# A change to a kernel

A Trainium2 kernel in raw Bass. Each change is traced through the code before it is run; then its result is given, and at the end why.

## The inputs

From the reference program:

~~~python
D_MODEL = 1024
BATCH = 1
SEQ = 512
DEPTH = 2
F32 = jnp.float32
N_MIXERS = 4
N_META = 16
EXPAND = 2
D_INNER = EXPAND * D_MODEL
RMS_EPS = 1e-6
LN_EPS = 1e-5
ROPE_THETA = 10000.0
Q_BLOCK = 128
HY_SHORT = 3
HY_EMB = 33
HY_BANDS = (HY_EMB - 1) // 2
HY_HIDDEN = 64
HY_SHORT_DECAY_PCT = 0.3
HY_LONG_DECAY_PCT = 1.5
HY_DECAY_TARGET = 1e-2
HY_FILTER_EPS = 1e-6
DA_HEAD_DIM = 64
DA_V_DIM = 2 * DA_HEAD_DIM
DA_HEADS = D_INNER // DA_V_DIM
DA_QK = DA_HEADS * 2 * DA_HEAD_DIM
DA_NORM_EPS = 1e-5
GDN_HEAD_DIM = 128
GDN_V_HEADS = D_INNER // GDN_HEAD_DIM
GDN_K_HEADS = GDN_V_HEADS // 2
GDN_QK = GDN_K_HEADS * GDN_HEAD_DIM
GDN_SHORT = 3
GDN_CHUNK = 64
CF_WIDTH = 31
N_A = (DEPTH + 3) // N_MIXERS
N_B = (DEPTH + 2) // N_MIXERS
N_C = (DEPTH + 1) // N_MIXERS
N_D = DEPTH // N_MIXERS
DEPTH_2 = 1
HEAD_DIM = 64
NEG_INF = -1e30
Q_BLOCK_2 = 64
A_HEADS = 8
IDX_HEADS = 8
IDX_DIM = 32
DSA_TOPK_MAX = 256
B_HEADS = 8
B_KV_HEADS = 2
B_GROUP = B_HEADS // B_KV_HEADS
CMP_LEN = 32
def setup_inputs(seed=0):
    out = dict(first_inputs(seed))
    for name, value in second_inputs(seed + 1).items():
        if name != "x":
            out[name + "_2"] = value
    return out
def setup_inputs(seed=0):
    import zlib
    import numpy as np
    out = dict(_drawn_inputs(seed))
    spreads = {}
    factors = {'hy_f_b1': 8.0,
     'hy_f_b2': 6.544,
     'hy_f_b3': 5.294,
     'hy_f_freq': 6.596,
     'da_subln': 3.635,
     'norm_mix_2': 4.785,
     'pe_k_2': 8.0,
     'w1_k_2': 2.672,
     'w2_k_2': 2.895,
     'pe_v_2': 3.696,
     'norm_ffn_2': 2.826,
     'b_group_2': 5.207,
     'b_expert_2': 6.355,
     'norm_final_2': 2.825}
    for name, (base, spread) in spreads.items():
        noise = np.random.default_rng([zlib.crc32(name.encode()), seed]).standard_normal(out[name].shape)
        drawn = base * np.exp(spread * noise) if base else spread * noise
        out[name] = jnp.asarray(drawn.astype(out[name].dtype))
    for name, factor in factors.items():
        out[name] = (out[name] * factor).astype(out[name].dtype)
    return out
~~~

## The kernel

This version passes the check below. Parts that the changes do not touch are left out, as marked.

~~~python
import math
import numpy as np
import concourse.bass as bass
from concourse import mybir
from contextlib import ExitStack
F32 = mybir.dt.float32
F32R = mybir.dt.float32r
I32 = mybir.dt.int32
U32 = mybir.dt.uint32
ALU = mybir.AluOpType
ACT = mybir.ActivationFunctionType
AX = mybir.AxisListType
T = 528
L = 512
# ... lines 15 to 30 left out
    def mark(self, name, *event):
        return self.step(name, event, 1)
# ... lines 33 to 45 left out
    def wait_ge(self, name, *event):
        self.until(name, self.signals.reached(name, event))
    def own(self, name):
        self.until(name, self.signals.counts.get(name, 0))
# ... lines 50 to 54 left out
    def then_inc(self, handle, by):
        return self
# ... lines 57 to 62 left out
def mm3(e, out, l, r, start, stop):
    e.matmul(out, lhsT=l[0], rhs=r[0], start=start, stop=False)
    e.matmul(out, lhsT=l[0], rhs=r[1], start=False, stop=False)
    return e.matmul(out, lhsT=l[1], rhs=r[0], start=False, stop=stop)
def hi_part(e, hi, src, scale=1.0):
    return e.activation(hi, src, ACT.Copy, bias=0.0, scale=scale)
def lo_part(e, lo, src, hi):
    return e.tensor_tensor(lo, src, hi.bitcast(F32), ALU.subtract)
# ... lines 71 to 89 left out
def build(nc, stack, I, C, out):
    S = Signals()
    mark, land = S.mark, S.land
    def sb(name, shape, dt, at):
        return nc.alloc_sbuf_tensor_at(name, shape, dt, offset=at, align_bytes=16)
# ... lines 95 to 234 left out
    def scalar_weights(e, w, last):
        for i in each_chunk("scalar", last):
# ... lines 237 to 259 left out
            hi_part(e, split_of(i)[0], raw_of(i)).then_inc(*mark("w.hi", i))
    def lo_weights(e, w, engine, last):
        for i in each_chunk(engine, last):
            if lo_by(i)[0] == f"w.lo.{engine}":
# ... lines 264 to 269 left out
                lo_part(e, lo, raw_of(i), hi).then_inc(*mark(*lo_by(i)))
    at = RING + 8192 * 7
# ... lines 272 to 281 left out
    vec = sb("vec", [128, VECN], F32, at + 1536)
    at = (at + 1536 + 4 * VECN + 24 + 31) // 32 * 32
# ... lines 284 to 311 left out
    def sync_inputs(e, w):
        e.dma_start(xin[4][0:16, :], I["meta"]).then_inc(*land("x0"))
# ... lines 314 to 362 left out
    def scalar_inputs(e, w):
        w.wait_ge("in.pool", "ident")
        hi_part(e, identr[:], ident[:]).then_inc(*mark("in.act", "identr"))
# ... lines 366 to 378 left out
            e.tensor_copy(vec[:, 128 * b:128 * b + n], vectors_at(b)).then_inc(*mark("in.vec", "vec"))
# ... lines 380 to 420 left out
    def scalar_norm0(e, w):
# ... lines 422 to 426 left out
        for k in range(8):
            w.wait_ge("n0.vec", "scaled", k)
            hi_part(e, halves(hn_h[:, k, :]), scaled_in(k)).then_inc(*mark("n0.act", "hi", k))
# ... lines 430 to 441 left out
    def vector_norm0(e, w):
        vector_scaled(e, w, 0)
        vector_scaled(e, w, 1)
        for k in range(8):
            w.wait_ge("n0.act", "hi", k)
            lo_part(e, halves(hn_l[:, k, :]), scaled_in(k), halves(hn_h[:, k, :])).then_inc(*mark("n0.vec", "lo", k))
# ... lines 448 to 501 left out
    def tensor_hyena(e, w):
        for kind, x, step in HY:
# ... lines 504 to 519 left out
            for k in range(8):
                normed(w, k)
                for i in range(2):
                    a, b = 264 * i, 264 * i + 264
                    t = mm3(e, pr[:, i, 0:264], (wh[:, k, c], wl[:, k, c]), (hn_h[:, k, a:b], hn_l[:, k, a:b]), k == 0, k == 7)
# ... lines 525 to 534 left out
    def scalar_hyena(e, w):
        last = first["hyo", 0] - 1
        for kind, x, step in HY:
            pr = pairs[step % 4]
            w.wait_ge("in.vec", "mb")
            if kind == "net":
                w.wait_ge("hy.vec", "angle", x)
                act(e, hid0[:, 0:530], fa[:], ACT.Sin).then_inc(*mark("hy.act", "net", x))
                if x == 2:
                    first_norm_over(w)
                    w.wait_ge("hy.act", "net", 2)
                    for hi, src in hdn_pieces(slice(0, 64)):
                        hi_part(e, hi, src).then_inc(*mark("hy.act", "hdn"))
# ... lines 548 to 577 left out
            e.scalar_tensor_tensor(x, y, -c, x, ALU.mult, ALU.add).then_inc(*mark("vec"))
# ... lines 579 to 583 left out
    def vector_hyena(e, w):
        last = first["hyo", 0] - 1
        for kind, x, step in HY:
# ... lines 587 to 602 left out
            if x == (5, 1, 0):
                w.wait_ge("hy.act", "hdn")
                for (hi, src), (lo, _) in zip(hdn_pieces(slice(0, 64)), hdn_pieces(slice(64, 128))):
                    lo_part(e, lo, src, hi).then_inc(*mark("hy.vec", "hdn"))
# ... lines 607 to 627 left out
        for kind, x, step in HY:
# ... lines 629 to 762 left out
    def scalar_w4(e, w, c):
# ... lines 764 to 766 left out
        hi_part(e, w4h[:], w4s[:]).then_inc(*mark("cv.act", "w4", c))
    def gpsimd_w4(e, w, c):
        w.wait_ge("cv.act", "w4", c)
        lo_part(e, w4l[0:64], w4s[0:64], w4h[0:64]).then_inc(*mark("cv.pool", "w4", c))
# ... lines 771 to 876 left out
    def scalar_turned(e, w, c):
# ... lines 878 to 882 left out
        for i, n in enumerate(TILE):
            hi_part(e, (vTh[i] if i < 2 else vTx)[0:n], vb[i][0:n, :].rearrange("p (m c) -> p m c", m=2)).then_inc(*mark("cv.act", "vT", c, i))
    def scalar_sums(e, w, c):
        for i, n in enumerate(TILE):
# ... lines 887 to 889 left out
            hi_part(e, (flh[i] if i < 2 else flx)[0:n], fsum[0:n, i]).then_inc(*mark("cv.act", "fl", c, i))
    def vector_turned(e, w, c):
        if c:
            w.wait_ge("cv.pe", "freq", c - 1, 4)
        for i in range(3):
# ... lines 895 to 897 left out
            lo_part(e, lo[:], src.rearrange("p (m c) -> p m c", m=2), hi[:]).then_inc(*mark("cv.vec", "vT", c, i))
    def vector_sums(e, w, c, i):
        hi, lo, src = (flh[i], fll[i], fsum[:, i]) if i < 2 else (flx[0:9], flx[0:9], fsum[0:9, i])
        w.wait_ge("cv.act", "fl", c, i)
        lo_part(e, lo[:], src, hi[:]).then_inc(*mark("cv.vec", "fl", c, i))
    def tensor_freq(e, w, c, z, part):
# ... lines 904 to 920 left out
        for slot in range(2):
# ... lines 922 to 925 left out
            for t, ((tiles, left_), kind) in enumerate(terms):
                for i in range(2):
                    w.wait_ge("cv.vec", name, c, i)
                    mm3(e, out, tiles[i], (h[i][:, kind, :], l[i][:, kind, :]), t == 0 and i == 0, False)
# ... lines 930 to 942 left out
    def scalar_product(e, w, c, z):
# ... lines 944 to 953 left out
        hi_part(e, Y_h[0:n, z], rr[(c + z) % 2][0:n]).then_inc(*mark("cv.act", "Y", c, z))
# ... lines 955 to 975 left out
    def gpsimd_freq(e, w, c, z):
        w.wait_ge("cv.act", "Y", c, z)
        if z < 4:
# ... lines 979 to 981 left out
            lo_part(e, Y_l[:, z], rr[(c + z) % 2][:], Y_h[:, z]).then_inc(*mark("cv.pool", "Y", c, z))
        else:
            lo_part(e, Y_h[0:17, 4], rr[(c + z) % 2][0:17], Y_h[0:17, 4]).then_inc(*mark("cv.pool", "Y", c, z))
    def tensor_back(e, w, c, h):
# ... lines 986 to 990 left out
        for z in range(4):
            par, f = divmod(z, 2)
            w.wait_ge("cv.pool", "Y", c, z)
            for b, slot, m in ((bs, par, (0, 5)[par]), (bd, 1 - par, (1, 4)[par])):
                mm3(e, b[:, 0:266], (Y_h[:, z, slot, cc], Y_l[:, z, slot, cc]), (mats_h[:, m, f, :], mats_l[:, m, f, :]), z == 0, False)
# ... lines 996 to 1014 left out
    def scalar_out(e, w, c, h):
        w.wait_ge("cv.vec" if c == 7 else "cv.pool", "y", c, h)
        hi_part(e, yh[:, 2 * c + h, :], y_of(c, h)).then_inc(*mark("cv.act", "y", c, h))
# ... lines 1018 to 1036 left out
    def gpsimd_back(e, w, c, h):
# ... lines 1038 to 1043 left out
        lo_part(e, yl[:, ch, :], y_s, yh[:, ch, :]).then_inc(*mark("cv.pool", "yl", c, h))
# ... lines 1045 to 1071 left out
    def scalar_conv(e, w):
        hyena_over(w)
        scalar_w4(e, w, 0)
        def matrix(m):
            w.wait_ge("m")
            hi_part(e, mats_h[:, m], raw_matrix(m)).then_inc(*mark("cv.act", "mats", m))
        matrix(0)
        matrix(1)
        hi_part(e, tl_x[:], tl_raw[:]).then_inc(*mark("cv.act", "tl"))
# ... lines 1081 to 1090 left out
        for k in range(2):
            hi_part(e, lf[k][:, :, 0:2], lf_raw[:, k, :, 0:2]).then_inc(*mark("cv.act", "lf"))
            hi_part(e, lf[k][:, :, 4], lf_raw[:, k, :, 2]).then_inc(*mark("cv.act", "lf"))
        hi_part(e, lb_x[:], lb_raw[:]).then_inc(*mark("cv.act", "lb"))
# ... lines 1095 to 1115 left out
    def vector_conv(e, w):
        hyena_over(w)
        def matrix(m):
            w.wait_ge("cv.act", "mats", m)
            lo_part(e, mats_l[:, m], raw_matrix(m), mats_h[:, m]).then_inc(*mark("cv.vec", "mats", m))
# ... lines 1121 to 1126 left out
        lo_part(e, tl_x[32:41], tl_raw[32:41], tl_x[32:41]).then_inc(*mark("cv.vec", "tl"))
# ... lines 1128 to 1142 left out
        for k in range(2):
            lo_part(e, lf[k][:, :, 2:4], lf_raw[:, k, :, 0:2], lf[k][:, :, 0:2]).then_inc(*mark("cv.vec", "lf"))
            x = lf[k][32:41, :, 4]
            lo_part(e, x, lf_raw[32:41, k, :, 2], x).then_inc(*mark("cv.vec", "lf"))
        w.wait_ge("cv.act", "lb")
        lo_part(e, lb_x[32:49], lb_raw[32:49], lb_x[32:49]).then_inc(*mark("cv.vec", "lb"))
# ... lines 1149 to 1182 left out
    def gpsimd_conv(e, w):
        hyena_over(w)
        def matrix(m):
            w.wait_ge("cv.act", "mats", m)
            lo_part(e, mats_l[:, m], raw_matrix(m), mats_h[:, m]).then_inc(*mark("cv.pool", "mats", m))
# ... lines 1188 to 1230 left out
    rt1, rt2 = stat[:, 24:29], stat[:, 32:37]
# ... lines 1232 to 1260 left out
    def tensor_hyo(e, w):
# ... lines 1262 to 1265 left out
        for m in range(8):
# ... lines 1267 to 1271 left out
            for i in range(2):
# ... lines 1273 to 1275 left out
                for k in range(16):
# ... lines 1277 to 1283 left out
                    t = mm3(e, out_half(m, i), (wh[:, k, :], wl[:, k, :]), (yh[:, k, c], yl[:, k, c]), k == 0, k == 15)
# ... lines 1285 to 1345 left out
                vector_tile(e, w, m, i)
        vector_root(e, w, 0)
    def gpsimd_hyo(e, w):
        conv_over(w)
        for m in range(8):
            lo_weights(e, w, "pool", first["hyo", m] + 1 if m < 7 else first["da", 0, 2])
    def vector_low(e, w, z, k):
        c = slice(*HALF[z])
        w.wait_ge("n1.act", "hi", z, k)
        e.scalar_tensor_tensor(hn_l[:, k, c], hT[:, k, c], V["pre1"][:, k:k + 1], hn_h[:, k, c].bitcast(F32), ALU.mult,
                               ALU.subtract).then_inc(*mark("n1.vec", "lo", z, k))
    def vector_step(e, w, z, k):
        c = slice(*HALF[z])
        if z:
            w.wait_ge("hyo.act", "r")
        else:
            w.wait_ge("hyo.pe", "r", 0)
        w.wait_ge("hyo.vec", "evicted", k, z)
        e.tensor_tensor(oT[:, k, c], oT[:, k, c], r1[:, c] if z else bank[7][:, 0:272], ALU.mult).then_inc(*mark("n1.vec", "scaled", z, k))
        w.wait_ge("n1.vec", "scaled", z, k)
        w.wait_ge("keep", "back")
        e.tensor_tensor(hT[:, k, c], hT[:, k, c], oT[:, k, c], ALU.add).then_inc(*mark("n1.vec", "h", z, k))
        if k:
            vector_low(e, w, z, k - 1)
    def scalar_step(e, w, z, k):
        c = slice(*HALF[z])
        w.wait_ge("n1.vec", "h", z, k)
        hi_part(e, hn_h[:, k, c], hT[:, k, c], V["pre1"][:, k:k + 1]).then_inc(*mark("n1.act", "hi", z, k))
        w.wait_ge("w.done", first["hyo", 7])
        act(e, sq8[:, k, c], hT[:, k, c], ACT.Square).then_inc(*mark("n1.act", "sq", z, k))
    og = sb("og", [128, 16, L], F32, A)
    at = A + 32768
    qk_h, qk_l, vt_h, vt_l, zb = [], [], [], [], []
    for i in range(2):
        qk_h.append(sb(f"qk_h{i}", [128, L + T], F32R, at))
        qk_l.append(sb(f"qk_l{i}", [128, L + T], F32R, at + 4160))
        vt_h.append(sb(f"vt_h{i}", [128, 5, 128], F32R, at + 8320))
        vt_l.append(sb(f"vt_l{i}", [128, 5, 128], F32R, at + 10880))
        zb.append(sb(f"zb{i}", [128, L], F32, at + 13440))
# ... lines 1385 to 1392 stand in the diff
    qr1, qs1 = (sb(n, [128, T], F32, at + 5504 + 2112 * i) for i, n in enumerate(("qr1", "qs1")))
    at += 5504 + 4224 + 256
    rrb = sb("rrb", [128, T], F32, at)
    tz = sb("tz", [128, 256], F32, at + 2112)
    at += 2112 + 1024
    assert at <= TOP
    spare = [RING + 8192 * i + 4096 for i in range(7)]
    cs_t, sn_t, qr0, qs0, p1a, p1b, ov = (sb(f"sp{i}", [128, T], F32, s) for i, s in enumerate(spare))
    p1 = [p1a, p1b]
    sc = [ps[:, 2 + 2 * m:4 + 2 * m, :] for m in range(2)]
    tbank, mbank, pbank = bank[6], bank[7], [bank[0], bank[1]]
    def p1_of(h, i):
        return p1[i % 2] if h < 15 else (qr1, qs1)[i % 2]
    def rotations_over(w):
        w.wait_ge("da.vec", "qk", 15, 0)
        w.wait_ge("da.vec", "qk", 15, 1)
    aside.append([sb(f"aside2{x}", [128, 2048], F32R, A + 67584 + 8192 * j) for j, x in enumerate("hl")])
    ogh = sb("ogh", [128, 16, L], F32R, HN)
    ogl = sb("ogl", [128, 16, L], F32R, A + 32768)
    values = ov[:, 16:T].rearrange("p (j d) -> p j d", j=4)
    QR, QS = (qr0, qr1), (qs0, qs1)
    DA = [("unit", 0, s, i) for s in range(3) for i in range(2)]
    DA += [("unit", 0, 3, 0), ("norm", 0), ("unit", 0, 3, 1), ("plain", 0, 0), ("plain", 0, 1), ("z", 0, 3, 0), ("rotated", 0, 0), ("silu", 0, 0), ("z", 0, 3, 1),
           ("rotated", 0, 1), ("silu", 0, 1), ("v16", 0), ("turn_v", 0), ("low_v", 0)]
    for h in range(15):
        for i in range(4):
            if i == 1 and h:
                DA.append(("pv", h - 1))
            if h < 15:
                DA.append(("unit", h + 1, i, 0))
            if i:
                DA.append(("turn_p", h, i - 1))
            elif h:
                DA.append(("turn_p", h - 1, 3))
            if i == 2 and h:
                DA.append(("mean_sq", h - 1))
            if i == 3 and h < 15:
                DA.append(("v16", h + 1))
            DA.append(("scores", h, i))
# ... lines 1432 to 1449 left out
    DA += [("hi_w", DAO), ("turn_p", 14, 3), ("scores", 15, 0), ("lo_w", DAO), ("weigh", 15, 0), *of("og_hi", 0, 1), ("hi_w", DAO + 1), ("weighed", 15, 0),
           *of("og_lo", 0, 1)]
    DA += [("pv", 14), ("turn_p", 15, 0), ("scores", 15, 1), ("part", 0, 0), ("part", 1, 0), ("lo_w", DAO + 1), ("weigh", 15, 1), *of("og_hi", 2, 3, 4),
           ("weighed", 15, 1), *of("og_lo", 2, 3)]
    DA += [("turn_p", 15, 1), ("mean_sq", 14), ("scores", 15, 2), ("part", 0, 1), ("part", 1, 1), *parts_of(2, 3), *of("og_lo", 4), ("weigh", 15, 2),
           *of("og_hi", 5, 6), ("weighed", 15, 2), *of("og_lo", 5, 6), ("normal", 10), ("normal", 11)]
    DA += [("turn_p", 15, 2), ("scores", 15, 3), *parts_of(4, 5, 6), ("weigh", 15, 3), ("table", 15), *of("og_hi", 7, 8), ("weighed", 15, 3),
           *of("og_lo", 7, 8)]
    DA += [("turn_p", 15, 3), *of("og_hi", 9, 10, 11), *of("og_lo", 9, 10), *parts_of(7), ("pv", 15), *parts_of(8), *of("og_lo", 11), ("mean_sq", 15),
           ("hi_w", DAO + 2), *parts_of(9, 10), ("last", 12), ("last", 13), ("og_hi", 12), ("og_lo", 12), *parts_of(11), ("last", 14), ("og_hi", 13), ("og_lo", 13),
           ("last", 15), ("og_hi", 14), ("og_lo", 14), ("og_hi", 15), ("og_lo", 15), ("lo_w", DAO + 2), *parts_of(12, 13, 14, 15)]
    da_turn = {x: n for n, x in enumerate(x for x in DA if x[0] in ("turn_v", "turn_p", "normal"))}
# ... lines 1462 to 1466 left out
    def turn_free(w, x):
        if da_turn[x]:
            was, *of = da_turn_at[da_turn[x] - 1]
            w.wait_ge("da.vec", {"turn_v": "v0", "turn_p": "pT", "normal": "normal"}[was], *of)
# ... lines 1471 to 1489 left out
    def tensor_first(e, w, s, i, k):
# ... lines 1491 to 1494 left out
        w.wait_ge("n1.vec", "lo", i, k)
        t = mm3(e, first_bank(s, i)[:, 0:half], (wh[:, k, :], wl[:, k, :]), (hn_h[:, k, a:a + half], hn_l[:, k, a:a + half]), k == 0, k == 7)
# ... lines 1497 to 1512 left out
    def tensor_first_norm(e, w, i):
        if i == 0:
            w.wait_ge("n1.vec", "acc")
            w.wait_ge("hyo.act", "r")
            tensor_sums(e, w, sq8[:, 0], range(5)).then_inc(*mark("n1.pe", "sum"))
        else:
            w.wait_ge("n1.vec", "r")
            for z in range(2):
                tensor_spread(e, w, rt2, z).then_inc(*mark("n1.pe", "r", z))
    def tensor_da(e, w):
        tensor_first_head(e, w)
        for x in DA:
# ... lines 1525 to 1528 left out
            elif kind == "unit" and (h or of[0] == 3):
# ... lines 1530 to 1536 left out
                for k in range(8):
                    if (h, s, i, k) == (0, 3, 1, 4):
                        tensor_first_norm(e, w, 1)
                    w.wait_ge("n1.vec", "lo", 1, k)
                    t = mm3(e, p[:, 0:half], (wh[:, k, :], wl[:, k, :]), (hn_h[:, k, a:a + half], hn_l[:, k, a:a + half]), k == 0, k == 7)
# ... lines 1542 to 1545 left out
            elif kind == "v16":
                w.wait_ge("da.act", "unit", h, 2, 1)
                w.wait_ge("n1.act", "r", 0)
                if h >= 2:
                    w.wait_ge("da.vec", "ms", h - 2)
                e.transpose(mbank[0:16, 384:512], ov[:, 0:16], ident[:]).then_inc(*mark("da.pe", "v16", h))
            elif kind == "turn_v":
                w.wait_ge("da.act", "unit", h, 2, 1)
                turn_free(w, x)
                w.wait_ge("n1.act", "r", 0)
                w.wait_ge("n1.act", "r", 1)
                for j in range(4):
                    t = e.transpose(tbank[:, 128 * j:128 * j + 128], ov[:, 16 + 128 * j:144 + 128 * j], ident[:])
                t.then_inc(*mark("da.pe", "v", h))
            elif kind == "scores":
                i, = of
                w.wait_ge("da.vec", "qk", h, 0)
                w.wait_ge("da.vec", "qk", h, 1)
                if h or i:
                    w.wait_ge("da.act", "exp", *((h, i - 1) if i else (h - 1, 3)), 1)
                q = slice(128 * i, 128 * i + 128)
                qk = (qk_h[b], qk_l[b])
                for y in range(2):
                    ks = slice(L + 264 * y, L + 264 * y + 264)
                    for l, r in ((0, 0), (0, 1), (1, 0)):
                        for m in range(2):
                            c = slice(64 * m, 64 * m + 64)
                            t = e.matmul(sc[m][:, y, 0:264], lhsT=qk[l][c, q], rhs=qk[r][c, ks], start=(l + r == 0), stop=(l == 1))
                            if y and l:
                                t.then_inc(*mark("da.pe", "scores", h, i, m))
            elif kind == "turn_p":
                i, = of
                p = p0[i % 2]
                c = slice(128 * i, 128 * i + 128)
                w.wait_ge("da.vec", "p", h, i)
                turn_free(w, x)
                for j in range(4):
                    t = e.transpose(tbank[:, 128 * j:128 * j + 128], p[:, 16 + 128 * j:144 + 128 * j], ident[:])
                t.then_inc(*mark("da.pe", "p", h, i))
                if h:
                    w.wait_ge("da.act", "sq", h - 1)
                if i == 3 and h < 15:
                    w.wait_ge("da.vec", "v16", h + 1)
                e.transpose(mbank[0:16, c], p[:, 0:16], ident[:]).then_inc(*mark("da.pe", "p16", h, i))
            elif kind == "pv":
                for i in range(4):
# ... lines 1592 to 1601 stand in the diff
                for j in range(4):
                    t = e.matmul(mbank[:, 384 + j:385 + j], lhsT=sq[b][:, 128 * j:128 * j + 128], rhs=ones[:, 0:1], start=True, stop=True)
                t.then_inc(*mark("da.pe", "ms", h))
            elif kind == "normal":
                turn_free(w, x)
                tensor_normal(e, w, h, tbank)
            elif kind == "last":
                w.wait_ge("da.act", "exp", 15, 3, 1)
                tensor_normal(e, w, h, bank[2 + h % 4])
            elif kind == "part":
                tensor_part(e, w, of[0], h)
    def dao_bank(m):
        return bank[m % 6]
    def tensor_part(e, w, m, k):
        n = first["dao", m]
        wh, wl = parts(n)
        if k == 0:
            if m < 2:
                w.wait_ge("da.vec", "unit", 15, 3, m)
            elif m < 6:
                w.wait_ge("da.vec", "normal", 12 + (m + 2) % 4)
            else:
                w.wait_ge("dao.vec", "evicted", m - 6)
        w.wait_ge(*lo_by(n))
        w.wait_ge("dao.vec", "lo", k)
        t = mm3(e, dao_bank(m), (wh[:, k, :], wl[:, k, :]), (ogh[:, k, :], ogl[:, k, :]), k == 0, k == 15)
        if k == 15:
            t.then_inc(*mark("w.done", n))
    def tensor_normal(e, w, h, b):
        w.wait_ge("da.vec", "rms", h // 4)
        for j in range(4):
            t = e.matmul(b[:, 128 * j:128 * j + 128], lhsT=ms[:, 4 * h + j:4 * h + j + 1].broadcast_to([128, 128]), rhs=ident[:], start=True, stop=True)
        t.then_inc(*mark("da.pe", "normal", h))
    def vector_normal(e, w, h, b):
        w.wait_ge("da.pe", "normal", h)
        w.wait_ge("da.vec", "og", h)
        e.tensor_tensor(og[:, h, :], og[:, h, :], b, ALU.mult).then_inc(*mark("da.vec", "normal", h))
    def scalar_first(e, w, s, i):
        width, half, a = unit_at(s, i)
# ... lines 1641 to 1647 left out
    def scalar_first_head(e, w):
# ... lines 1649 to 1665 left out
        w.wait_ge("n1.pe", "sum")
        act(e, rt2, bank[6][:, 304:309], ACT.Sqrt, bias=eps6, scale=1.0 / D).then_inc(*mark("n1.act", "sqrt"))
        act(e, stat[:, 41:42], eps6, ACT.Exp).then_inc(*mark("n1.act", "table"))
        for z in range(2):
            a, b = HALF[z]
            w.wait_ge("n1.pe", "r", z)
            act(e, rrb[:, a:b], bank[7 - z][:, 0:b - a], ACT.Copy).then_inc(*mark("n1.act", "r", z))
    def scalar_da(e, w):
        scalar_first_head(e, w)
        for kind, h, *of in DA:
            b = h % 2
            if kind == "z" or kind == "unit" and h:
                s, i = of
                n = first["da", h, s]
                width, half, a = unit_at(s, i)
                sl = slice(half * i, half * i + half)
                src = pbank[i][:, 0:half]
                scalar_weights(e, w, min(n + 1, first["dao", 0] - 1))
                if s == 3:
                    w.wait_ge("da.vec", "unit", h, s, i)
                elif i:
                    w.wait_ge("w.done", n)
                else:
                    w.wait_ge("da.pe", "unit", h, s)
                if s < 2:
                    if h:
                        w.wait_ge("da.vec", "qk", h - 1, s)
                    act(e, QR[s][:, sl], src, ACT.Copy, scale=0.125 if s == 0 else 1.0).then_inc(*mark("da.act", "unit", h, s, i))
                elif s == 2:
                    if h:
                        w.wait_ge("da.pe", "v16", h - 1)
                        w.wait_ge("da.vec", "v", h - 1)
                    act(e, ov[:, sl], src, ACT.Copy).then_inc(*mark("da.act", "unit", h, s, i))
                else:
                    if h or i:
                        w.wait_ge("da.vec", "silu", *((h, 0) if i else (h - 1, 1)))
                    act(e, tz[:], zb[b][:, sl], ACT.Tanh, scale=0.5).then_inc(*mark("da.act", "unit", h, s, i))
            elif kind == "rotated":
                s, = of
                width = L if s == 0 else T
                d = slice(0, L) if s == 0 else slice(L, L + T)
                w.wait_ge("da.vec", "turned", h, s)
                if h >= 2:
                    w.wait_ge("da.pe", "scores", h - 2, 3, 1)
                hi_part(e, qk_h[b][:, d], QR[s][:, 0:width]).then_inc(*mark("da.act", "qk", h, s))
            elif kind == "turn_v":
                w.wait_ge("da.vec", "v0", h)
                if h >= 2:
                    w.wait_ge("da.pe", "pv", h - 2)
                hi_part(e, vt_h[b][:, 0:4, :], values).then_inc(*mark("da.act", "v", h))
# ... lines 1716 to 1724 stand in the diff
                mx, ls = stat[:, z:z + 2], stat[:, z + 2:z + 4]
                p = [p0[i % 2], p1_of(h, i)]
                for m in range(2):
                    w.wait_ge("da.vec", "max", h, i, m)
                    act(e, halves(p[m][:]), sc[m][:, :, 0:264], ACT.Exp, bias=mx[:, m:m + 1],
                        accum=ls[:, m:m + 1]).then_inc(*mark("da.act", "exp", h, i, m))
            elif kind == "weigh":
                i, = of
                z = 8 + 8 * (i % 2)
                ls, p = stat[:, z + 2:z + 4], [p0[i % 2], p1_of(h, i)]
                w.wait_ge("da.vec", "lam1", h, i)
                act(e, p[1][:], p[1][:], ACT.Copy, scale=ls[:, 1:2]).then_inc(*mark("da.act", "p1", h, i))
            elif kind == "turn_p":
                i, = of
                c = slice(128 * i, 128 * i + 128)
                w.wait_ge("da.pe", "p", h, i)
                if h:
                    w.wait_ge("da.pe", "pv", h - 1)
# ... lines 1743 to 1749 stand in the diff
                if h >= 2:
                    w.wait_ge("da.pe", "ms", h - 2)
                act(e, sq[b][:, 0:L], mbank, ACT.Square).then_inc(*mark("da.act", "sq", h))
            elif kind == "hi_w":
                scalar_weights(e, w, h)
            elif kind == "table":
                act(e, stat[:, 40:41], eps6, ACT.Sqrt).then_inc(*mark("da.act", "table"))
            elif kind == "og_hi":
                w.wait_ge("da.vec", "normal", h)
                w.wait_ge("w.done", DAO - 1)
                hi_part(e, ogh[:, h, :], og[:, h, :]).then_inc(*mark("dao.act", "hi", h))
            elif kind == "mean_sq" and h % 4 == 3:
                c = ms[:, 4 * h - 12:4 * h + 4]
                w.wait_ge("da.vec", "ms", h)
                act(e, c, c, ACT.Sqrt, bias=eps5, scale=1.0 / 128).then_inc(*mark("da.act", "rms", h // 4))
    def vector_da(e, w):
        for z in range(2):
            for k in range(8):
                vector_step(e, w, z, k)
                if (z, k) == (0, 1):
                    vector_tile(e, w, 7, 1)
                if (z, k) == (0, 4):
                    vector_root(e, w, 1)
            vector_low(e, w, z, 7)
        lo_weights(e, w, "vec", first["da", 0, 3])
        for n in (4, 2, 1):
            if n < 4:
                w.wait_ge("n1.vec", "tree", n)
            w.wait_ge("n1.act", "sq", 1, 7)
            e.tensor_tensor(sq8[:, 0:n], sq8[:, 0:n], sq8[:, n:2 * n], ALU.add).then_inc(*(mark("n1.vec", "tree", n // 2) if n > 1 else mark("n1.vec", "acc")))
        lo_weights(e, w, "vec", first["da", 1, 0])
        w.wait_ge("n1.act", "sqrt")
        e.reciprocal(rt2, rt2).then_inc(*mark("n1.vec", "r"))
        for kind, h, *of in DA:
            b = h % 2
            if kind == "z" or kind == "unit" and h:
                s, i = of
                n = first["da", h, s]
                lo_weights(e, w, "vec", min(n + 1, first["dao", 0] - 1))
                if s == 3:
                    sl = slice(256 * i, 256 * i + 256)
                    if i:
                        w.wait_ge("w.done", n)
                    else:
                        w.wait_ge("da.pe", "unit", h, s)
                    w.wait_ge("n1.act", "r", 0)
                    w.wait_ge("n1.act", "r", 1)
                    e.tensor_tensor(zb[b][:, sl], pbank[i][:, 0:256], rrb[:, 16 + 256 * i:272 + 256 * i], ALU.mult).then_inc(*mark("da.vec", "unit", h, s, i))
            elif kind == "silu":
                i, = of
                sl = slice(256 * i, 256 * i + 256)
                w.wait_ge("da.act", "unit", h, 3, i)
                e.scalar_tensor_tensor(zb[b][:, sl], tz[:], 1.0, zb[b][:, sl], ALU.add, ALU.mult).then_inc(*mark("da.vec", "silu", h, i))
            elif kind == "plain":
                s, = of
                width = L if s == 0 else T
                w.wait_ge("da.pool", "rope", h, s)
                e.tensor_tensor(QR[s][:, 0:width], QR[s][:, 0:width], QS[s][:, 0:width], ALU.add).then_inc(*mark("da.vec", "first", s))
            elif kind == "rotated":
                s, = of
                width = L if s == 0 else T
                d = slice(0, L) if s == 0 else slice(L, L + T)
                w.wait_ge("da.pool", "rope", h, s)
                if h == 0:
                    w.wait_ge("da.vec", "first", s)
                    w.wait_ge("n1.act", "r", 0)
                    w.wait_ge("n1.act", "r", 1)
                    e.tensor_tensor(QR[s][:, 0:width], QR[s][:, 0:width], rrb[:, T - width:T], ALU.mult).then_inc(*mark("da.vec", "turned", h, s))
                else:
                    e.tensor_tensor(QR[s][:, 0:width], QR[s][:, 0:width], QS[s][:, 0:width], ALU.add).then_inc(*mark("da.vec", "turned", h, s))
                w.wait_ge("da.act", "qk", h, s)
                lo_part(e, qk_l[b][:, d], QR[s][:, 0:width], qk_h[b][:, d]).then_inc(*mark("da.vec", "qk", h, s))
            elif kind == "turn_v":
                w.wait_ge("da.pe", "v", h)
                w.wait_ge("da.pe", "v16", h)
                e.tensor_tensor(values, tbank.rearrange("p (j d) -> p j d", j=4), wide(rt2[:, 1:5], 128), ALU.mult).then_inc(*mark("da.vec", "v0", h))
            elif kind == "low_v":
                w.wait_ge("da.act", "v", h)
                lo_part(e, vt_l[b][:, 0:4, :], values, vt_h[b][:, 0:4, :]).then_inc(*mark("da.vec", "v", h))
                if h == 0 and s == 1:
                    for t in (cs_t, sn_t):
# ... lines 1831 to 1837 stand in the diff
                z = 8 + 8 * (i % 2)
                mx, ls = stat[:, z:z + 2], stat[:, z + 2:z + 4]
                p = [p0[i % 2], p1_of(h, i)]
                if h or i >= 2:
                    w.wait_ge("da.pe", "p16", *((h, i - 2) if i >= 2 else (h - 1, i + 2)))
                for m in range(2):
                    w.wait_ge("da.pe", "scores", h, i, m)
                    e.tensor_reduce(mx[:, m:m + 1], sc[m][:, :, 0:264], AX.XY, ALU.max, negate=True).then_inc(*mark("da.vec", "max", h, i, m))
            elif kind == "weigh":
                i, = of
                z = 8 + 8 * (i % 2)
                ls, p = stat[:, z + 2:z + 4], [p0[i % 2], p1_of(h, i)]
                w.wait_ge("da.act", "exp", h, i, 1)
                e.reciprocal(ls, ls).then_inc(*mark("da.vec", "rsum", h, i))
                w.wait_ge("da.vec", "rsum", h, i)
                e.tensor_tensor(ls[:, 1:2], ls[:, 1:2], stat[:, 2:3], ALU.mult).then_inc(*mark("da.vec", "lam1", h, i))
            elif kind == "weighed":
                i, = of
                z = 8 + 8 * (i % 2)
                ls, p = stat[:, z + 2:z + 4], [p0[i % 2], p1_of(h, i)]
                w.wait_ge("da.act", "p1", h, i)
                e.scalar_tensor_tensor(p[0][:], p[0][:], ls[:, 0:1], p[1][:], ALU.mult, ALU.add).then_inc(*mark("da.vec", "p", h, i))
            elif kind == "turn_p":
                i, = of
                c = slice(128 * i, 128 * i + 128)
                w.wait_ge("da.act", "pT", h, i)
# ... lines 1864 to 1870 stand in the diff
                e.scalar_tensor_tensor(og[:, h, :], og[:, h, :], stat[:, 3:4], zb[b][:], ALU.mult, ALU.mult).then_inc(*mark("da.vec", "og", h))
            elif kind == "mean_sq":
                w.wait_ge("da.pe", "ms", h)
                e.tensor_copy(ms[:, 4 * h:4 * h + 4], mbank[:, 384:388]).then_inc(*mark("da.vec", "ms", h))
                if h % 4 == 3:
                    c = ms[:, 4 * h - 12:4 * h + 4]
                    w.wait_ge("da.act", "rms", h // 4)
                    e.reciprocal(c, c).then_inc(*mark("da.vec", "rms", h // 4))
            elif kind == "normal":
                vector_normal(e, w, h, tbank)
            elif kind == "last":
                vector_normal(e, w, h, bank[2 + h % 4])
            elif kind == "lo_w":
                lo_weights(e, w, "vec", h)
            elif kind == "og_lo":
                if h < 4:
                    w.wait_ge("da.pe", "scores", 14, 3, 1)
                elif h < 7:
                    w.wait_ge("da.pe", "pv", 14)
                elif h < 11:
                    w.wait_ge("da.pe", "scores", 15, 3, 1)
                else:
                    w.wait_ge("da.pe", "pv", 15)
# ... lines 1894 to 1900 stand in the diff
                if s < 2 and i == 1:
                    width = unit_at(s, i)[0]
                    c = slice(T - width, T)
                    w.wait_ge("rope")
                    if h:
                        w.wait_ge("n1.vec", "rope")
                    w.wait_ge(f"swap{s}", h)
                    e.tensor_tensor(QR[s][:, 0:width], QR[s][:, 0:width], cs_t[:, c], ALU.mult).then_inc(*mark("da.pool", "rope", h, s))
                    e.tensor_tensor(QS[s][:, 0:width], QS[s][:, 0:width], sn_t[:, c], ALU.mult).then_inc(*mark("da.pool", "rope", h, s))
    oT2 = sb("oT2", [128, 8, L], F32, A)
    tabs = sb("tabs", [128, 4, L], F32, A + 16384)
    frq = sb("frq", [128, 4], F32, A + 24576 + 2560)
    cmask = sb("cmask", [128, 4, 32], F32, A + 24576 + 1024)
    sqa2 = sb("sqa2", [128, L], F32, A + 95232)
    st2 = sb("st2", [128, 16], F32, A + 24576 + 3104)
    by_p1, by_n2 = st2[:, 0:4], st2[:, 4:8]
    aside.append([sb("aside3h", [128, 768], F32R, A + 92160), sb("aside3l", [128, 768], F32R, A + 29184)])
    aside.append(aside[2])
    aside.append([sb(f"aside4{x}", [128, 1024], F32R, A + 83968 + 4096 * j) for j, x in enumerate("hl")])
    swaps = sb("swaps", [128, 2, 128], F32, A + 24576 + 3392)
    aside.append([sb("aside5h", [128, 1024], F32R, A + 61952), sb("aside5l", [128, 1024], F32R, A + 40960)])
    pi = sb("pi", [128, L], I32, A + 84224)
    pf = sb("pf", [128, L], F32, A + 86272)
    an = sb("an", [128, L], F32, A + 88320)
    ay = sb("ay", [128, L], F32, A + 90368)
    def dao_out(m, i=None):
        return dao_bank(m) if i is None else bank[1 + i][:, 0:256]
    def tokens(i=None):
        return slice(0, L) if i is None else slice(256 * i, 256 * i + 256)
    def tile(m, i):
        return (m,) if i is None else (m, i)
    def tensor_columns(e, x, blocks):
        for j in blocks:
            t = e.matmul(bank[6][:, 304 + j:305 + j], lhsT=x[:, 128 * j:128 * j + 128], rhs=ones[:, 0:1], start=True, stop=True)
        return t
    def tensor_along(e, b, r, blocks):
        for n, j in enumerate(blocks):
            t = e.matmul(b[:, 128 * n:128 * n + 128], lhsT=r[:, j:j + 1].broadcast_to([128, 128]), rhs=ident[:], start=True, stop=True)
# ... lines 1939 to 1950 left out
    def tensor_dao(e, w):
# ... lines 1952 to 1957 left out
        for i in range(2):
            w.wait_ge("dao.vec", "evicted", 1 + i)
            c = tokens(i)
            for k in range(16):
# ... lines 1962 to 1967 left out
                t = mm3(e, dao_out(7, i), (wh[:, k, :], wl[:, k, :]), (ogh[:, k, c], ogl[:, k, c]), k == 0, k == 15)
# ... lines 1969 to 2011 left out
                e.tensor_copy(pf[:], pi[:]).then_inc(*mark("vec"))
# ... lines 2013 to 2054 left out
    at = A + 24576
# ... lines 2056 to 2063 left out
    at = A + 29184
# ... lines 2065 to 2075 left out
    at = B
# ... lines 2077 to 2093 left out
    at = B
# ... lines 2095 to 2140 left out
    def tensor_project_part(e, w, x, k, z=None):
# ... lines 2142 to 2149 left out
        t = mm3(e, px_bank(x)[0:c.stop - c.start, t], (wh[:, k, c], wl[:, k, c]), (hn_h[:, k, t], hn_l[:, k, t]), k == 0, k == 7)
# ... lines 2151 to 2187 left out
        hi, lo, tab, scale, _ = ROT[rot]
# ... lines 2189 to 2205 left out
    def scalar_project(e, w, x):
# ... lines 2207 to 2212 left out
        elif x > 9 and rot is not None and ROT[rot][4]:
            left(w, x)
            hi_part(e, ROT[rot][4][0], turning(rot)[0][:]).then_inc(*mark("px.act", "plain", rot))
    def scalar_rotated(e, w, rot):
# ... lines 2217 to 2224 left out
        hi_part(e, ROT[rot][0], src).then_inc(*mark("px.act", "turned", rot))
# ... lines 2226 to 2255 left out
    def vector_project(e, w, x):
# ... lines 2257 to 2267 left out
        elif x in values_at:
            e.tensor_tensor(vraw[x][:], b, rr2[:], ALU.mult).then_inc(*mark("px.vec", "left", x))
        else:
# ... lines 2271 to 2274 left out
            if ROT[rot][4]:
                hi, lo = ROT[rot][4]
                w.wait_ge("px.act", "plain", rot)
                lo_part(e, lo, r[:], hi).then_inc(*mark("px.vec", "plain", rot))
    def vector_rotated(e, w, rot):
        hi, lo = ROT[rot][0:2]
# ... lines 2281 to 2290 left out
        if 3 <= rot < 8:
            lo_part(e, lo, b, hi).then_inc(*mark("px.vec", "turned", rot))
# ... lines 2293 to 2393 left out
    def scalar_mix_step(e, w, z, k):
# ... lines 2395 to 2398 left out
        hi_part(e, hn_h[:, k, c], h, V["mix"][:, k:k + 1]).then_inc(*mark("n2.act", "hi", z, k))
# ... lines 2400 to 2521 left out
    def tensor_gate(e, w, n):
        for x in pieces_of(n):
# ... lines 2524 to 2531 left out
            for k in (2 * p, 2 * p + 1):
                t = mm3(e, bank[7], (wh[:, k, cs], wl[:, k, cs]), (hn_h[:, k, 0:L], hn_l[:, k, 0:L]), k == 0, k == 7)
# ... lines 2534 to 2694 left out
        to, of = place_of(n, 0)
# ... lines 2696 to 2699 left out
        to, of = place_of(n, 1)
# ... lines 2701 to 2799 left out
    at = B + 32768
# ... lines 2801 to 2803 left out
    at = A + 38400
# ... lines 2805 to 2827 left out
    def scalar_windows_before(e, w):
        w.wait_ge("cp.vec", "w2k0")
        hi_part(e, w2k_h[:], w2k[:]).then_inc(*mark("cp.act", "w2k"))
        w.wait_ge("cmp")
        hi_part(e, w2v_h[:], w2r[:, 1, :], 0.5).then_inc(*mark("cp.act", "w2v"))
    def vector_windows_before(e, w):
# ... lines 2834 to 2843 left out
        lo_part(e, w2k_l[:], w2k[:], w2k_h[:]).then_inc(*mark("cp.vec", "w2k"))
# ... lines 2845 to 2850 left out
    def vector_windows(e, w, z):
# ... lines 2852 to 2863 left out
        lo_part(e, kx_l[:], kx[:], kx_h[:]).then_inc(*mark("cp.vec", "kx", z))
    def scalar_windows(e, w, z):
# ... lines 2866 to 2868 left out
        hi_part(e, kx_h[:], kx[:]).then_inc(*mark("cp.act", "kx", z))
    def tensor_hidden(e, w, z):
# ... lines 2871 to 2874 left out
        for x in range(16):
            t = mm3(e, bank[2 + z][:, 0:64], (wh[:, x, :], wl[:, x, :]),
# ... lines 2877 to 2880 left out
    def scalar_hidden(e, w, z):
# ... lines 2882 to 2886 left out
        for g in range(2):
            hi_part(e, hd_h[:, z, g], heads4(hid[:, z, g, :])).then_inc(*mark("cp.act", "hd", z, g))
    def vector_hidden(e, w, z):
# ... lines 2890 to 2893 left out
        for g in range(2):
            w.wait_ge("cp.act", "hd", z, g)
            lo_part(e, hd_l[:, z, g], heads4(hid[:, z, g, :]), hd_h[:, z, g]).then_inc(*mark("cp.vec", "hd", z, g))
    def tensor_kv(e, w):
        w.wait_ge("cp.vec", "w2k")
        w.wait_ge("cp.vec", "peT")
        for g in range(2):
            w.wait_ge("cp.vec", "hd", 0, g)
            t = mm3(e, bank[4][:, 32 * g:32 * g + 32], (w2k_h[:, g, :], w2k_l[:, g, :]), (hd_h[:, 0, g, 0, :], hd_l[:, 0, g, 0, :]), True, True)
        t.then_inc(*mark("cp.pe", "kc"))
        w.wait_ge("cp.vec", "w2v")
        for g in range(2):
            w.wait_ge("cp.vec", "hd", 1, g)
            t = mm3(e, bank[5][:, 64 * g:64 * g + 64], (hd_h[:, 1, g].rearrange("p a n -> p (a n)"), hd_l[:, 1, g].rearrange("p a n -> p (a n)")),
                    (w2v_h[:], w2v_l[:]), True, True)
        t.then_inc(*mark("cp.pe", "vc"))
    def scalar_kv(e, w):
        w.wait_ge("cp.pe", "kc")
        hi_part(e, kc_h[:], bank[4][:, 0:64].rearrange("p (g n) -> p g n", g=2)).then_inc(*mark("cp.act", "kc"))
        w.wait_ge("cp.pe", "vc")
        act(e, vc[:], bank[5][:, 0:128].rearrange("p (g d) -> p g d", g=2), ACT.Copy).then_inc(*mark("cp.act", "vc"))
    def vector_kv(e, w):
        w.wait_ge("cp.act", "kc")
        lo_part(e, kc_l[:], bank[4][:, 0:64].rearrange("p (g n) -> p g n", g=2), kc_h[:]).then_inc(*mark("cp.vec", "kc"))
    def tensor_compressed(e, w, i, step):
        if step == 0:
# ... lines 2920 to 2929 left out
            for a in range(4):
                w.wait_ge("px.vec", "plain", 8 + a)
                t = mm3(e, b[:, 64 * a:64 * a + 64], (qn_h[:, a, q], qn_l[:, a, q]), kc, False, a == 3)
# ... lines 2933 to 3091 left out
    def tensor_out2(e, w):
        nsa_over(w)
        for i in range(16):
# ... lines 3095 to 3101 left out
            for k in range(4):
                w.wait_ge("o2.vec", "o", z, k)
                t = mm3(e, bank[m % 4], (wh[:, k, c], wl[:, k, c]), (branch[z][0][:, k, :], branch[z][1][:, k, :]), k == 0, k == 3)
# ... lines 3105 to 3108 left out
        for g in range(4):
# ... lines 3110 to 3112 left out
            for j in range(2):
# ... lines 3114 to 3118 left out
                for k in range(8):
                    w.wait_ge("o2.vec", "merged", k)
                    t = mm3(e, bank[m % 4], (wh[:, k, 128 * j:128 * j + 128], wl[:, k, 128 * j:128 * j + 128]),
# ... lines 3122 to 3127 left out
    def scalar_out2(e, w):
        nsa_over(w)
        for z in "ab":
            hi, lo, src = branch[z]
            for k in range(4):
                hi_part(e, hi[:, k, :], src[:, k, :]).then_inc(*mark("o2.act", "o", z, k))
        for i in range(16):
            z, m = "ab"[i // 8], i % 8
            scalar_weights(e, w, first["br", z, m // 4] + 1)
            if z == "b":
                w.wait_ge("o2.vec", "sum", m)
                hi_part(e, m_h[:, m, :], br["b"][:, m, :], 0.5).then_inc(*mark("o2.act", "merged", m))
# ... lines 3140 to 3151 left out
    def vector_out2(e, w):
        nsa_over(w)
        for z in "ab":
            hi, lo, src = branch[z]
            for k in range(4):
                w.wait_ge("o2.act", "o", z, k)
                lo_part(e, lo[:, k, :], src[:, k, :], hi[:, k, :]).then_inc(*mark("o2.vec", "o", z, k))
# ... lines 3159 to 3196 left out
    at = A
# ... lines 3198 to 3410 left out
        earlier, up_to = scan[1][:, 15:47], scan[1][:, 16:48]
# ... lines 3412 to 3495 left out
    def scalar_turn_x(e, w, n):
        for g in range(2):
# ... lines 3498 to 3501 left out
            hi_part(e, hi, src).then_inc(*mark("mo.act", "xT", n, g))
    def vector_turn_x(e, w, n):
        for g in range(2):
            hi, lo, src = x_parts(n, g)
            w.wait_ge("mo.act", "xT", n, g)
            lo_part(e, lo, src, hi).then_inc(*mark("mo.vec", "xT", n, g))
    def tensor_gate_up(e, w, n):
        b, x = bank[2 + n % 2], xT[n % 2]
        for g in range(2):
# ... lines 3511 to 3516 left out
            for k in range(4):
                t = mm3(e, b, (x[0][:, 4 * g + k, :], x[1][:, 4 * g + k, :]), (wh[:, k, :], wl[:, k, :]), g == 0 and k == 0, g == 1 and k == 3)
# ... lines 3519 to 3542 left out
    def scalar_turn_a(e, w, n):
# ... lines 3544 to 3546 left out
        hi_part(e, aT[n % 2][0][:], a_source(n)).then_inc(*mark("mo.act", "aT", n))
    def vector_turn_a(e, w, n):
        w.wait_ge("mo.act", "aT", n)
        lo_part(e, aT[n % 2][1][:], a_source(n), aT[n % 2][0][:]).then_inc(*mark("mo.vec", "aT", n))
    def tensor_down(e, w, n):
# ... lines 3552 to 3556 left out
        for g in range(2):
            if n:
                w.wait_ge("mo.act", "y", n - 1, g)
            for k in range(2):
                t = mm3(e, bank[6 + g], (x[0][:, k, :], x[1][:, k, :]), (wh[:, k, 512 * g:512 * g + 512], wl[:, k, 512 * g:512 * g + 512]), k == 0, k == 1)
# ... lines 3562 to 3758 left out
        upcoming.update(sync=0, gather=0, scalar=0, vec=0, pool=0, choose=0)
    begin()
    for engine in (sync, scalar, vector, gpsimd, tensor):
        engine(Dry(), Waits(Dry(), S))
    for name in S.counts:
        S.handles[name] = stack.enter_context(nc.semaphore("s_" + name.replace(".", "_")))
# ... lines 3765 to 3781 left out
    lo, hi = math.log(1e-2) / 1.5, math.log(1e-2) / 0.3
    deltas = np.abs(np.linspace(lo, hi, E, dtype=np.float32))
    decay = np.exp(-t * deltas[None, :]).astype(np.float32)
    both = np.zeros((2, 265, E), np.float32)
    both[0] = decay[0:265]
# ... lines 3787 to 3847 left out
_USED = ["x", "meta", "norm_pre", "norm_post", "hy_w_in", "hy_b_in", "hy_conv_w", "hy_conv_b", "hy_f_w1", "hy_f_b1",
# ... lines 3849 to 3856 left out
    arrays, I, C = {}, {}, {}
# ... lines 3858 to 3860 left out
        I[name] = nc.dram_tensor("in_" + name, a.shape, mybir.dt.from_np(a.dtype), kind="ExternalInput").ap()
# ... lines 3862 to 3869 left out
~~~

## The check

Each version is built for the chip and then run in the instruction-level simulator with its race detector on. The run must end, and the outputs must be finite and agree with the reference within bounds. A version can fail by a data race, a semaphore race, a deadlock, NaN or inf, wrong values, a read of memory that it has not written, or a refusal by the build. The simulator fills memory that was never written with NaN and refuses most reads of bytes that still belong to an earlier tile.

## Change 1, to the kernel above

~~~diff
--- before.py
+++ after.py
@@ -1385,8 +1385,8 @@
         at += 15488
     pT_h = sb("pT_h", [128, 4, L], F32R, at)
     pT_l = sb("pT_l", [128, 4, L], F32R, at + 8192)
-    pM_h = sb("pM_h", [16, L], F32R, at + 16384)
-    pM_l = sb("pM_l", [16, L], F32R, at + 18432)
+    pM = sb("pM", [80, L], F32R, at + 16384)
+    vM = [x[0:80, 4, :] for x in vt_h]
     at += 20480
     p0 = [sb(f"p0{i}", [128, T], F32, at + 2112 * i) for i in range(2)]
     ms = sb("ms", [128, 64], F32, at + 5504 + 4224)
@@ -1592,10 +1592,10 @@
                     w.wait_ge("da.vec", "pT", h, i)
                 w.wait_ge("da.vec", "pM", h)
                 w.wait_ge("da.vec", "v16", h)
-                for j in range(5):
-                    n = 16 if j == 4 else 128
-                    r = (pM_h[:], pM_l[:]) if j == 4 else (pT_h[:, j, :], pT_l[:, j, :])
-                    t = mm3(e, mbank, (vt_h[b][0:n, j, :], vt_l[b][0:n, j, :]), r, j == 0, j == 4)
+                for j in range(4):
+                    mm3(e, mbank, (vt_h[b][:, j, :], vt_l[b][:, j, :]), (pT_h[:, j, :], pT_l[:, j, :]), j == 0, False)
+                w.wait_ge("da.pool", "meta", h)
+                t = e.matmul(mbank, lhsT=vM[b], rhs=pM[:], start=False, stop=True)
                 t.then_inc(*mark("da.pe", "pv", h))
             elif kind == "mean_sq":
                 w.wait_ge("da.act", "sq", h)
@@ -1716,9 +1716,10 @@
             elif kind == "v16":
                 w.wait_ge("da.pe", "v16", h)
                 w.wait_ge("n1.vec", "r")
+                w.wait_ge("da.pool", "gaps")
                 if h >= 2:
                     w.wait_ge("da.pe", "pv", h - 2)
-                hi_part(e, vt_h[b][0:16, 4, :], mbank[0:16, 384:512], rt2[0:16, 0:1]).then_inc(*mark("da.act", "v16", h))
+                hi_part(e, vM[b][0:16], mbank[0:16, 384:512], rt2[0:16, 0:1]).then_inc(*mark("da.act", "v16", h))
             elif kind == "scores":
                 i, = of
                 z = 8 + 8 * (i % 2)
@@ -1743,7 +1744,9 @@
                 hi_part(e, pT_h[:, :, c], tbank.rearrange("p (j q) -> p j q", j=4)).then_inc(*mark("da.act", "pT", h, i))
                 if i == 3:
                     w.wait_ge("da.pe", "p16", h, 3)
-                    hi_part(e, pM_h[:], mbank[0:16, :]).then_inc(*mark("da.act", "pM", h))
+                    if h == 0:
+                        w.wait_ge("da.pool", "gaps")
+                    hi_part(e, pM[0:16], mbank[0:16, :]).then_inc(*mark("da.act", "pM", h))
             elif kind == "pv":
                 w.wait_ge("da.pe", "pv", h)
                 act(e, og[:, h, :], mbank, ACT.Copy).then_inc(*mark("da.act", "og", h))
@@ -1831,7 +1834,7 @@
                         e.tensor_tensor(t[:], t[:], rrb[:], ALU.mult).then_inc(*mark("n1.vec", "rope"))
             elif kind == "v16":
                 w.wait_ge("da.act", "v16", h)
-                e.scalar_tensor_tensor(vt_l[b][0:16, 4, :], mbank[0:16, 384:512], rt2[0:16, 0:1], vt_h[b][0:16, 4, :].bitcast(F32), ALU.mult,
+                e.scalar_tensor_tensor(vM[b][64:80], mbank[0:16, 384:512], rt2[0:16, 0:1], vM[b][0:16].bitcast(F32), ALU.mult,
                                        ALU.subtract).then_inc(*mark("da.vec", "v16", h))
             elif kind == "scores":
                 i, = of
@@ -1864,7 +1867,7 @@
                 lo_part(e, pT_l[:, :, c], tbank.rearrange("p (j q) -> p j q", j=4), pT_h[:, :, c]).then_inc(*mark("da.vec", "pT", h, i))
                 if i == 3:
                     w.wait_ge("da.act", "pM", h)
-                    lo_part(e, pM_l[:], mbank[0:16, :], pM_h[:]).then_inc(*mark("da.vec", "pM", h))
+                    lo_part(e, pM[32:48], mbank[0:16, :], pM[0:16]).then_inc(*mark("da.vec", "pM", h))
             elif kind == "pv":
                 w.wait_ge("da.act", "og", h)
                 w.wait_ge("da.vec", "silu", h, 1)
@@ -1894,7 +1897,23 @@
                 w.wait_ge("dao.act", "hi", h)
                 lo_part(e, ogl[:, h, :], og[:, h, :], ogh[:, h, :]).then_inc(*mark("dao.vec", "lo", h))
     def gpsimd_da(e, w):
+        w.wait_ge("n1.act", "r", 0)
+        for x in (*vM, pM[:]):
+            e.memset(x.bitcast(F32), 0.0).then_inc(*mark("da.pool", "gaps"))
+        w.own("da.pool")
         for kind, h, *of in DA:
+            if kind == "v16":
+                w.wait_ge("da.act", "v16", h)
+                w.own("w.lo.pool")
+                w.own("da.pool")
+                e.tensor_copy(vM[h % 2][32:48], vM[h % 2][0:16]).then_inc(*mark("da.pool", "v16", h))
+                w.own("da.pool")
+            elif kind == "turn_p" and of[0] == 3:
+                w.wait_ge("da.act", "pM", h)
+                w.own("w.lo.pool")
+                w.own("da.pool")
+                e.tensor_copy(pM[64:80], pM[0:16]).then_inc(*mark("da.pool", "meta", h))
+                w.own("da.pool")
             if kind == "unit":
                 s, i = of
                 lo_weights(e, w, "pool", min(first["da", h, s] + 1, first["dao", 0] - 1))
~~~

### Trace

1. The hunks, in order.
 - Buffers: `pM_h` and `pM_l` ([16, L] each) become one `pM` [80, L] at the old `pM_h` offset. `vM[b]` names partitions 0:80 of `vt_h[b][:, 4, :]`.
 - Tensor `pv`: four `mm3` calls and one K=80 matmul into `mbank`, after a new wait on `("da.pool", "meta", h)`.
 - Scalar `v16`: waits for `gaps` and writes `vM[b][0:16]`.
 - Scalar `turn_p`, i=3: waits for `gaps` at h=0 and writes `pM[0:16]`.
 - Vector `v16`: the low part goes to `vM[b][64:80]`.
 - Vector `turn_p`: the low part goes to `pM[32:48]`.
 - GpSimd: three memsets after `n1.act r 0`, then a copy at `v16` (0:16 to 32:48 of `vM`) and a copy at `turn_p` 3 (0:16 to 64:80 of `pM`).

2. Arithmetic. The matmul contracts over partitions 0:80. Rows 0:16 give v_hi·p_hi. Rows 32:48 give v_hi (GpSimd copy) times p_lo (Vector). Rows 64:80 give v_lo (Vector) times p_hi (GpSimd copy). Those are the three products of the removed `mm3` for j=4. Rows 16:32 and 48:64 are zero in both operands. The low-times-low product was absent before too. The accumulation starts at j=0 with `start=True`; the fifth group adds with `start=False, stop=True` on the same 512 columns, one bank. The values hold.

3. Placement. `at` starts at A+32768, and two passes of 15488 give A+63744, so `pM` is A+80128 to A+82176. The old `pM_l` ended at A+84224, so nothing grows. `vt_h[b]` has slot 4 on all 128 partitions, so 0:80 lies inside it. `aside2l` covers A+75776 to A+83968 and overlaps `pM`, as it overlapped the old pair. Its use is evidently that of `("hi_w", DAO + 2)`, listed after `("pv", 15)`. The new write `meta 15` precedes `pv 15` through the tensor wait, so it adds no later access.

4. Never-written bytes. Is every row of 0:80 written before `pv 0`? The memsets cover all three operands. Scalar's `v16` waits for `gaps`, so its 0:16 write follows them. Vector's `v16` waits for `da.act v16`, hence also follows. Scalar's first `pM[0:16]` waits for `gaps`, and Vector's `pM[32:48]` waits for `da.act pM`. The GpSimd copies come after `w.own("da.pool")`. Three memsets share one event; `rope` likewise marks twice per event and is waited on as a whole, and `da.act v16` is also behind the last memset via the same wait. No stale zero can overwrite data.

5. Do the memsets hit bytes still used by the norm phase? They wait for `("n1.act", "r", 0)`. That follows `n1.pe r 0`, which follows `n1.vec r`, `n1.act sqrt`, `n1.pe sum`, and `n1.vec acc`. Vector reaches `acc` after all its `vector_step` calls, and `sq8` has then been read by the sum. The earlier scalar `v16` write to the same `vt_h[0]` slot was gated by `n1.vec r`, an earlier point in that chain, and by `da.pe v16`, which follows `n1.act r 0`. The placements of the older buffers are left out, so `vt_h[1]` and `pM` rest on that chain alone.

6. Reuse per head, middle trip h=7. Scalar overwrites `pM[0:16]` at `turn_p` 7,3 after `da.pe pv 6`. That `pv` waited for `meta 6`, so GpSimd's read of `pM[0:16]` and its write of 64:80 are finished, and Vector's read is covered by `da.vec pM 6`. For `vM[1]`, scalar waits for `pv 5`. `pv 5` waited for `meta 5`; on GpSimd `v16 5` stands before `turn_p 5,3`, and `w.own("da.pool")` forces its completion first. Tensor needs no separate `v16` wait: the cumulative count at `meta h` includes it. GpSimd's own next writes to `vM[1][32:48]` wait for `da.act v16 7`, which sits behind `pv 5`. These accesses are ordered.

7. Cross-core hazard on GpSimd. The Trainium skill (GPSIMD reference) warns that a Pool instruction reading partitions that another core wrote just before needs a semaphore wait. The copies read 0:16, written by ScalarE, and `own` stands on both sides of each. The memsets are disjoint in their three buffers, and `own` follows them.

8. Operand legality. GpSimd touches only SBUF here; PSUM reads stay on Vector and Scalar. Starts are 0, 32 and 64. Vector's forms take one input from PSUM and one from SBUF, within the one-PSUM-input limit of the skill's PSUM page. The matmul operands both start at partition 0, K=80. The memset is at F32 through a bitcast, and zero has the same bits either way. The copies keep F32R data that was already rounded. Nothing printed is out of rule.

9. PSUM bank use. The `v16` and `turn_p` waits around `mbank` remain. `pv` begins after `da.vec pM` and `da.vec v16`, so both readers of `mbank` have finished. The late `meta` wait only delays the last matmul.

10. Can the early wait lock up? GpSimd now stops before any `unit` trip until `n1.act r 0`. Tensor produces `n1.pe r 0` inside unit (0,3,1) at k=4, so it needs the low part of chunk `first["da",0,3]`. `gpsimd_hyo` has gone only to `first["da",0,2]`. Vector runs `lo_weights(..., first["da", 0, 3])` before the tree. If `lo_by` gives (0,3) to Vector, the chain closes; if to GpSimd, it is a cycle. The `lo_by` lines are left out. The two stopping points, 0,2 for GpSimd and 0,3 for Vector, agree with a (0,3) chunk on Vector but do not prove it. Rope for h=0 is delayed too, but its reader is Vector's `plain`, after `n1.vec r`, and nothing printed on the way to `r 0` waits for rope.

11. Steady state: GpSimd blocks at `turn_p h,3` after `unit (h+2,0,0)`, where it has prepared one chunk ahead. Tensor can reach `turn_p h,3` on that. At `v16 h+1` it stands after `unit (h+1,3,0)`, and that trip prepared the next chunk. Rope for h+1 is issued before `turn_p h,3`. No cycle appears.

12. Tail: GpSimd's cap is `first["dao",0] - 1`, and it now stays in the loop until `pM 15`. Tensor runs `part` for m=0 and m=1 before that, waiting on `lo_by` of those chunks. `DA` places `("lo_w", DAO)` and `("lo_w", DAO + 1)` just before them on Vector, which suggests Vector owns both. If GpSimd owned either, its work after the loop would come too late and a cycle would follow. The deciding lines are left out again.

13. Weighing. Data ordering, written bytes, values and operand rules close. The open items are the two chunk-ownership questions, both of which would give a deadlock. The printed Vector calls lean to the safe side in each. The riskiest new access is the memset of `vM` and `pM`, closed by `w.wait_ge("n1.act", "r", 0)` ahead of it and the `gaps` waits behind it. The forecast is a pass, with deadlock as the main alternative.

Verdict before the run: it passes the check (chance of passing: 66 in 100).

### Result

The version passed the check. It also gave the right result on a Trainium2 chip.

## Why change 1 passed

A near version failed with a data race:

~~~text
RaceCondition: Serialization hazard (Pool instruction with Q7 core 0 writing SBUF partitions 32-47 then Pool instruction with Q7 core 2 writing SBUF partitions 32-47): the earlier instruction is Pool instruction #242 and engine Pool is only synchronized with Pool instructions through #241 when the current instruction issues; two Q7 cores both reading, or both writing, the same 16 SBUF partitions at the same time can corrupt data and hang the Pool engine (seen on trn2 hardware). Make the Pool engine wait for the earlier instruction's completion before it issues the current one.
Earlier instruction:
[cut]
~~~

From that version to this one:

~~~diff
--- before.py
+++ after.py
@@ -1905,8 +1905,14 @@
             if kind == "v16":
                 w.wait_ge("da.act", "v16", h)
+                w.own("w.lo.pool")
+                w.own("da.pool")
                 e.tensor_copy(vM[h % 2][32:48], vM[h % 2][0:16]).then_inc(*mark("da.pool", "v16", h))
+                w.own("da.pool")
             elif kind == "turn_p" and of[0] == 3:
                 w.wait_ge("da.act", "pM", h)
+                w.own("w.lo.pool")
+                w.own("da.pool")
                 e.tensor_copy(pM[64:80], pM[0:16]).then_inc(*mark("da.pool", "meta", h))
+                w.own("da.pool")
             if kind == "unit":
                 s, i = of
~~~

The risky accesses are the two partition-shifting Pool copies. Q7 cores are counted from an operand's start partition, so `e.tensor_copy(vM[h % 2][32:48], vM[h % 2][0:16])` writes partitions 32-47 with core 0. A Pool operation over 128 partitions from start 0 writes the same partitions with core 2. The buffers may differ: the hazard is about the partitions, and program order does not hold the cores together.

The near version lacked the three `own` lines around each copy. Its message names core 0 writing 32-47 as instruction #242, then core 2 writing 32-47, with Pool synchronized only through #241. The earlier one is likely the `v16` copy and the later a `lo_part` or rope operation from start 0; the message cuts off the pair.

What prevents this is `w.own("da.pool")` after the copy. `w.own("w.lo.pool")` and `w.own("da.pool")` before it guard the opposite order. The copy to `pM[64:80]` has the same shape (core 0 against core 4) and the same three waits; its removal alone was not run. The deciding rule, two cores on one 16-partition group without a wait, comes from the message. The GPSIMD page of the Trainium skill gives the related fact that consecutive Pool instructions are no barrier between cores.

The trace in hindsight. The forecast was right. Step 7 came closest: it found that "`own` stands on both sides of each" copy. It tested only reads of another core's writes, and never the two cores writing 32-47. Step 13 is false in "The riskiest new access is the memset of `vM` and `pM`": the riskiest are the shifted copies, closed by the `own` waits. Step 12 is false in placing `("lo_w", DAO + 1)` just before the `part` entries: `DA` lists it after `("part", 0, 0)` and `("part", 1, 0)`, and only `("lo_w", DAO)` stands before them. 

Steps 10 and 12 rested on the left-out `lo_by` lines, step 3 guessed the use of `aside2l`, and step 11 took the order of rope from left-out `DA` lines. The pass settles the deadlock doubts of steps 10 and 12, which the passing version does not have.

To carry over. When a Pool instruction's output starts at another partition than its neighbours' operands, count the Q7 cores from each start and require a completion wait before and after it, even if the buffers differ.
